# Moving the high/low split of the first output-projection panel from ScalarE to VectorE, with the end of the attention phase reordered

A Trainium2 kernel in raw Bass, reviewed for correctness before it was run.

## The reference

~~~python
import jax
import jax.numpy as jnp
from jax import lax
import numpy as np
D_MODEL = 1024
BATCH = 1
SEQ = 512
DEPTH = 1
HEAD_DIM = 64
NSA_HEADS = 6
NSA_KV_HEADS = 2
NSA_GROUP = NSA_HEADS // NSA_KV_HEADS
CMP_BLOCK = 32
CMP_STRIDE = 16
CMP_HIDDEN = 256
SLC_BLOCK = 64
SLC_TOPN = 8
WIN = 512
NSA_QB = 64
FORCE_SCORE = 1e9
DIL_PAIRS = ((128, 1), (512, 4), (2048, 16))
DIL_HPG = 2
DIL_HEADS = DIL_HPG * len(DIL_PAIRS)
DIL_QB = 128
HG_HEADS = 4
HG_DIM = 64
HG_CHUNK = 64
LB_TINY = 1e-30
D_FF = 4 * D_MODEL
PLE_DIM = 256
EPS = 1e-6
NEG = -1e30
NSA_Q_W = NSA_HEADS * HEAD_DIM
NSA_KV_W = NSA_KV_HEADS * HEAD_DIM
DIL_W = DIL_HEADS * HEAD_DIM
HG_W = HG_HEADS * HG_DIM
IN_WIDTHS = (NSA_Q_W,) + (NSA_KV_W,) * 6 + (3 * NSA_HEADS,) + (DIL_W,) * 3 + (HG_W,) * 4
IN_TOTAL = sum(IN_WIDTHS)
MIX_W = NSA_Q_W + DIL_W + HG_W
kernel_name = 'hybrid_nsa_dilated_hgrn2_parallel'
def _rmsnorm(x, g):
    xf = x.astype(jnp.float32)
    y = xf * lax.rsqrt(jnp.mean(xf * xf, axis=-1, keepdims=True) + EPS)
    return (y * g.astype(jnp.float32)).astype(x.dtype)
def _softmax_masked(s, mask):
    s = jnp.where(mask, s, NEG)
    m = jnp.max(s, axis=-1, keepdims=True)
    e = jnp.where(mask, jnp.exp(s - m), 0.0)
    den = jnp.maximum(jnp.sum(e, axis=-1, keepdims=True), 1e-30)
    return e / den, (m + jnp.log(den))[..., 0]
def _alibi_slopes():
    n = NSA_HEADS + DIL_HEADS
    s = 2.0 ** (-8.0 * np.arange(1, n + 1) / n)
    quads = s.reshape(-1, 4)
    nsa = quads[:, 2:].reshape(-1)
    dil = quads[:, :2].reshape(-1)
    return jnp.asarray(nsa, jnp.float32), jnp.asarray(dil, jnp.float32)
def _compress(x, pos, w1, w2):
    B, Hk, S, Dh = x.shape
    n_cmp = (S - CMP_BLOCK) // CMP_STRIDE + 1
    idx = np.arange(n_cmp)[:, None] * CMP_STRIDE + np.arange(CMP_BLOCK)[None, :]
    blocks = jnp.take(x, jnp.asarray(idx.reshape(-1)), axis=2).reshape(B, Hk, n_cmp, CMP_BLOCK, Dh) + pos
    flat = blocks.reshape(B, Hk, n_cmp, CMP_BLOCK * Dh)
    return jax.nn.silu(flat @ w1) @ w2
def _nsa(q, kc, vc, ks, vs, kw, vw, gate_logits, cmp_pos, cmp_w1, cmp_w2, slopes):
    f32 = jnp.float32
    B, S, _ = q.shape
    dt = q.dtype
    qh = q.reshape(B, S, NSA_KV_HEADS, NSA_GROUP, HEAD_DIM).transpose(0, 2, 3, 1, 4) * (HEAD_DIM ** -0.5)
    def kvh(t):
        return t.reshape(B, S, NSA_KV_HEADS, HEAD_DIM).transpose(0, 2, 1, 3)
    gates = jax.nn.sigmoid(gate_logits.astype(f32)).reshape(B, S, NSA_KV_HEADS, NSA_GROUP, 3).transpose(0, 2, 3, 1, 4)
    k_cmp = _compress(kvh(kc), cmp_pos[0], cmp_w1[0], cmp_w2[0])
    v_cmp = _compress(kvh(vc), cmp_pos[1], cmp_w1[1], cmp_w2[1])
    n_cmp = k_cmp.shape[2]
    n_slc = S // SLC_BLOCK
    k_top = min(SLC_TOPN, n_slc)
    cmp_start = np.arange(n_cmp) * CMP_STRIDE
    cmp_end = jnp.asarray(cmp_start + CMP_BLOCK - 1)
    cmp_ctr = jnp.asarray(cmp_start + 0.5 * (CMP_BLOCK - 1), f32)
    slc_start = np.arange(n_slc) * SLC_BLOCK
    overlap = jnp.asarray(((cmp_start[:, None] < slc_start[None, :] + SLC_BLOCK)
                           & (cmp_start[:, None] + CMP_BLOCK > slc_start[None, :])).astype(np.float32))
    ks_blk = kvh(ks).reshape(B, NSA_KV_HEADS, n_slc, SLC_BLOCK, HEAD_DIM)
    vs_blk = kvh(vs).reshape(B, NSA_KV_HEADS, n_slc, SLC_BLOCK, HEAD_DIM)
    kw_pad = jnp.pad(kvh(kw), ((0, 0), (0, 0), (WIN, 0), (0, 0)))
    vw_pad = jnp.pad(kvh(vw), ((0, 0), (0, 0), (WIN, 0), (0, 0)))
    sl = slopes.reshape(1, NSA_KV_HEADS, NSA_GROUP, 1, 1)
    b_idx = jnp.arange(B)[:, None, None, None]
    h_idx = jnp.arange(NSA_KV_HEADS)[None, :, None, None]
    blk_ids = jnp.arange(n_slc)
    def block(i):
        q0 = i * NSA_QB
        t = q0 + jnp.arange(NSA_QB)
        tf = t.astype(f32)
        qi = lax.dynamic_slice_in_dim(qh, q0, NSA_QB, axis=3)
        gi = lax.dynamic_slice_in_dim(gates, q0, NSA_QB, axis=3)
        s_c = jnp.einsum('bkgqd,bknd->bkgqn', qi, k_cmp).astype(f32) - sl * jnp.abs(tf[:, None] - cmp_ctr[None, :])
        p_c, _ = _softmax_masked(s_c, cmp_end[None, :] <= t[:, None])
        o_c = jnp.einsum('bkgqn,bknd->bkgqd', p_c.astype(dt), v_cmp)
        imp = jnp.einsum('bkgqn,nm->bkqm', p_c, overlap)
        cur = (t // SLC_BLOCK)[:, None]
        forced = (blk_ids[None, :] == 0) | (blk_ids[None, :] == cur) | (blk_ids[None, :] == cur - 1)
        valid = blk_ids[None, :] <= cur
        score = jnp.where(valid, jnp.where(forced, FORCE_SCORE, imp), -FORCE_SCORE)
        top_s, top_i = lax.top_k(score, k_top)
        k_sel = ks_blk[b_idx, h_idx, top_i]
        v_sel = vs_blk[b_idx, h_idx, top_i]
        pos = top_i[..., None] * SLC_BLOCK + jnp.arange(SLC_BLOCK)
        m_s = (top_s >= 0)[..., None] & (pos <= t[:, None, None])
        dist = tf[:, None, None] - pos.astype(f32)
        s_s = jnp.einsum('bkgqd,bkqjld->bkgqjl', qi, k_sel).astype(f32) - sl[..., None] * dist[:, :, None]
        shp = s_s.shape
        p_s, _ = _softmax_masked(s_s.reshape(shp[0], shp[1], shp[2], shp[3], -1),
                                 m_s.reshape(shp[0], shp[1], 1, shp[3], -1))
        o_s = jnp.einsum('bkgqjl,bkqjld->bkgqd', p_s.reshape(shp).astype(dt), v_sel)
        kwi = lax.dynamic_slice_in_dim(kw_pad, q0, NSA_QB + WIN, axis=2)
        vwi = lax.dynamic_slice_in_dim(vw_pad, q0, NSA_QB + WIN, axis=2)
        kp = q0 - WIN + jnp.arange(NSA_QB + WIN)
        rel = t[:, None] - kp[None, :]
        m_w = (kp[None, :] >= 0) & (rel >= 0) & (rel < WIN)
        s_w = jnp.einsum('bkgqd,bknd->bkgqn', qi, kwi).astype(f32) - sl * rel.astype(f32)
        p_w, _ = _softmax_masked(s_w, m_w)
        o_w = jnp.einsum('bkgqn,bknd->bkgqd', p_w.astype(dt), vwi)
        o = gi[..., 0:1] * o_c + gi[..., 1:2] * o_s + gi[..., 2:3] * o_w
        return o.astype(dt)
    out = lax.map(block, jnp.arange(S // NSA_QB))
    return out.transpose(1, 0, 4, 2, 3, 5).reshape(B, S, NSA_Q_W)
def _dilated(q, k, v, slopes):
    f32 = jnp.float32
    B, S, _ = q.shape
    dt = q.dtype
    def heads(t):
        return t.reshape(B, S, DIL_HEADS, HEAD_DIM).transpose(0, 2, 1, 3)
    qh = heads(q) * (HEAD_DIM ** -0.5)
    kh = heads(k)
    vh = heads(v)
    groups = []
    for g, (w, d) in enumerate(DIL_PAIRS):
        hs = slice(g * DIL_HPG, (g + 1) * DIL_HPG)
        groups.append((qh[:, hs], kh[:, hs], vh[:, hs], slopes[hs], w, d))
    def block(i):
        q0 = i * DIL_QB
        t = q0 + jnp.arange(DIL_QB)
        outs, lses = [], []
        for qg, kg, vg, sg, w, d in groups:
            n_keys = w // d + 1
            dist = jnp.arange(n_keys) * d
            pos = t[:, None] - dist[None, :]
            idx = jnp.maximum(pos, 0).reshape(-1)
            qi = lax.dynamic_slice_in_dim(qg, q0, DIL_QB, axis=2)
            ki = jnp.take(kg, idx, axis=2).reshape(B, DIL_HPG, DIL_QB, n_keys, HEAD_DIM)
            vi = jnp.take(vg, idx, axis=2).reshape(B, DIL_HPG, DIL_QB, n_keys, HEAD_DIM)
            s = jnp.einsum('bhqd,bhqjd->bhqj', qi, ki).astype(f32) - sg[None, :, None, None] * dist.astype(f32)
            p, lse = _softmax_masked(s, pos >= 0)
            outs.append(jnp.einsum('bhqj,bhqjd->bhqd', p.astype(dt), vi))
            lses.append(lse)
        alpha = jax.nn.softmax(jnp.stack(lses), axis=0)
        return jnp.concatenate([outs[g] * alpha[g][..., None].astype(dt) for g in range(len(outs))], axis=1)
    out = lax.map(block, jnp.arange(S // DIL_QB))
    return out.transpose(1, 0, 3, 2, 4).reshape(B, S, DIL_W)
def _hgrn2(q, f_logit, inp, g, lb):
    f32 = jnp.float32
    B, S, _ = q.shape
    dt = q.dtype
    def heads(t):
        return t.astype(f32).reshape(B, S, HG_HEADS, HG_DIM).transpose(0, 2, 1, 3)
    qh, flh, vh = heads(q), heads(f_logit), heads(inp)
    lbh = lb.astype(f32).reshape(1, HG_HEADS, 1, HG_DIM)
    log_f = jnp.logaddexp(jnp.log(lbh + LB_TINY), jnp.log1p(-lbh) + jax.nn.log_sigmoid(flh))
    kh = -jnp.expm1(log_f)
    nc = S // HG_CHUNK
    def chunks(t):
        return t.reshape(B, HG_HEADS, nc, HG_CHUNK, HG_DIM).transpose(2, 0, 1, 3, 4)
    ar = jnp.arange(HG_CHUNK)
    causal = (ar[:, None] >= ar[None, :])[:, :, None]
    def step(state, xs):
        qc, kc, vc, lfc = xs
        b = jnp.cumsum(lfc, axis=2)
        diff = jnp.where(causal, b[:, :, :, None, :] - b[:, :, None, :, :], 0.0)
        decay = jnp.where(causal, jnp.exp(diff), 0.0)
        a = jnp.einsum('bhtd,bhsd,bhtsd->bhts', qc, kc, decay)
        o = jnp.einsum('bhts,bhse->bhte', a, vc) + jnp.einsum('bhtd,bhde->bhte', qc * jnp.exp(b), state)
        b_last = b[:, :, -1:, :]
        new_state = jnp.exp(b_last[:, :, 0, :])[..., None] * state + jnp.einsum('bhsd,bhse->bhde', kc * jnp.exp(b_last - b), vc)
        return new_state, o
    s0 = jnp.zeros((B, HG_HEADS, HG_DIM, HG_DIM), f32)
    _, o = lax.scan(step, s0, (chunks(qh), chunks(kh), chunks(vh), chunks(log_f)))
    o = o.transpose(1, 2, 0, 3, 4).reshape(B, HG_HEADS, S, HG_DIM)
    o = o * lax.rsqrt(jnp.mean(o * o, axis=-1, keepdims=True) + EPS)
    o = o.transpose(0, 2, 1, 3).reshape(B, S, HG_W) * jax.nn.silu(g.astype(f32))
    return o.astype(dt)
def setup_inputs(seed: int = 0) -> dict:
    key = jax.random.key(seed)
    ks = jax.random.split(key, 18)
    f32 = jnp.float32
    def nrm(k, shape, fan_in):
        return jax.random.normal(k, shape, f32) * (fan_in ** -0.5)
    def gain(k, shape):
        return 1.0 + 0.05 * jax.random.normal(k, shape, f32)
    return {
        'x': jax.random.normal(ks[0], (BATCH, SEQ, D_MODEL), f32),
        'p': jax.random.normal(ks[1], (DEPTH, BATCH, SEQ, PLE_DIM), f32),
        'w_in': nrm(ks[2], (DEPTH, D_MODEL, IN_TOTAL), D_MODEL),
        'w_out': nrm(ks[3], (DEPTH, MIX_W, D_MODEL), MIX_W),
        'cmp_pos': 0.02 * jax.random.normal(ks[4], (DEPTH, 2, CMP_BLOCK, HEAD_DIM), f32),
        'cmp_w1': nrm(ks[5], (DEPTH, 2, CMP_BLOCK * HEAD_DIM, CMP_HIDDEN), CMP_BLOCK * HEAD_DIM),
        'cmp_w2': nrm(ks[6], (DEPTH, 2, CMP_HIDDEN, HEAD_DIM), CMP_HIDDEN),
        'hg_lb': 0.1 * jax.random.normal(ks[7], (DEPTH, HG_W), f32),
        'g_pre_mix': gain(ks[8], (DEPTH, D_MODEL)),
        'g_post_mix': gain(ks[9], (DEPTH, D_MODEL)),
        'g_pre_mlp': gain(ks[10], (DEPTH, D_MODEL)),
        'g_post_mlp': gain(ks[11], (DEPTH, D_MODEL)),
        'w_up': nrm(ks[12], (DEPTH, D_MODEL, D_FF), D_MODEL),
        'w_down': nrm(ks[13], (DEPTH, D_FF, D_MODEL), D_FF),
        'g_ple': gain(ks[14], (DEPTH, D_MODEL)),
        'w_ple_gate': nrm(ks[15], (DEPTH, D_MODEL, D_MODEL), D_MODEL),
        'w_ple_proj': nrm(ks[16], (DEPTH, PLE_DIM, D_MODEL), PLE_DIM),
    }
def reference(x, p, w_in, w_out, cmp_pos, cmp_w1, cmp_w2, hg_lb, g_pre_mix, g_post_mix,
              g_pre_mlp, g_post_mlp, w_up, w_down, g_ple, w_ple_gate, w_ple_proj):
    nsa_slopes, dil_slopes = _alibi_slopes()
    sm = jax.nn.softmax(hg_lb.astype(jnp.float32), axis=0)
    lower_bounds = jnp.maximum(jnp.cumsum(sm, axis=0) - sm[0:1], 0.0)
    split_pts = [int(v) for v in np.cumsum(IN_WIDTHS)[:-1]]
    h = x
    for l in range(DEPTH):
        hn = _rmsnorm(h, g_pre_mix[l])
        proj = hn @ w_in[l]
        (nq, nkc, nvc, nks, nvs, nkw, nvw, ngate, dq, dk, dv, hq, hf, hi, hg) = jnp.split(proj, split_pts, axis=-1)
        o_nsa = _nsa(nq, nkc, nvc, nks, nvs, nkw, nvw, ngate, cmp_pos[l], cmp_w1[l], cmp_w2[l], nsa_slopes)
        o_dil = _dilated(dq, dk, dv, dil_slopes)
        o_hg = _hgrn2(hq, hf, hi, hg, lower_bounds[l])
        mix = jnp.concatenate([o_nsa, o_dil, o_hg], axis=-1) @ w_out[l]
        h = h + _rmsnorm(mix, g_post_mix[l])
        hn = _rmsnorm(h, g_pre_mlp[l])
        u = jnp.square(jax.nn.relu(hn @ w_up[l]))
        h = h + _rmsnorm(u @ w_down[l], g_post_mlp[l])
        gate = jax.nn.sigmoid(_rmsnorm(h, g_ple[l]) @ w_ple_gate[l])
        h = h + (p[l] @ w_ple_proj[l]) * gate
    return h
_drawn_inputs = setup_inputs
def setup_inputs(seed=0):
    import zlib
    import numpy as np
    out = dict(_drawn_inputs(seed))
    spreads = {}
    factors = {'cmp_pos': 6.727, 'g_ple': 23.925}
    for name, (base, spread) in spreads.items():
        noise = np.random.default_rng([zlib.crc32(name.encode()), seed]).standard_normal(out[name].shape)
        drawn = base * np.exp(spread * noise) if base else spread * noise
        out[name] = jnp.asarray(drawn.astype(out[name].dtype))
    for name, factor in factors.items():
        out[name] = (out[name] * factor).astype(out[name].dtype)
    return out
~~~

## The kernel before

This version passed the check below.

Parts that the change does not touch are left out, as marked.

~~~python
import concourse.bass as bass
from concourse import mybir
from contextlib import ExitStack
import numpy as np
P = 128
SEQ, DM, DFF, PLE = 512, 1024, 4096, 256
TT = SEQ // P
KT = DM // P
HD = 64
NH, NKV, NG = 6, 2, 3
CB, CS, NC, NCP = 32, 16, 31, 32
DIL = 4
MIX_ORDER = (0, 1, 2, 6, 7, 3, 4, 5)
PAN = 2048
EPS = 1e-6
NEG = -1e30
X_SPLIT = -40.0
LOG_TINY = float(np.log(1e-30))
N_IN = 18
G_PT = N_IN - 1
G_PLE = G_PT + 1
G_OUT = G_PLE + 1
G_MLP = G_OUT + 4
EIGHTHS, PAIRED = 8, 3
SKIP = 8 * PAIRED + 2
D_GATE = G_MLP + 4 * EIGHTHS
G_GATE = D_GATE - SKIP
N_PANELS = D_GATE + 4
C_NQ, C_KC, C_KS, C_VS, C_KW, C_VW, C_GT = 0, 384, 640, 768, 896, 1024, 1152
C_DQ, C_DK, C_DV, C_HQ, C_HF, C_HI, C_HG = 1170, 1554, 1938, 2322, 2578, 2834, 3090
# ... lines 31 to 33 left out
TB_NSA = TB_D12 + 2 * 2 * D12W
TB_CMP = TB_NSA + NH * SEQ
TB_RST = TB_CMP + NKV * TT * NG * NCP
TB_W = TB_RST + SEQ
SRD = 3
LEVELS = (2, 4, 8, 16, 32, 64)
HGC = 64
# ... lines 41 to 76 left out
def build(nc, xn, xt, wst, gpre, gvec, gpost, pos, w2, ctab, lmask, eye, out):
    fp32, f32r, i32 = mybir.dt.float32, mybir.dt.float32r, mybir.dt.int32
    ALU, ACT, AX = mybir.AluOpType, mybir.ActivationFunctionType, mybir.AxisListType
    ctx = ExitStack()
    with ctx:
        def sb(name, shape, dt):
            return ctx.enter_context(nc.sbuf_tensor(name, shape, dt))
        def sem(name):
            return ctx.enter_context(nc.semaphore(name))
# ... lines 86 to 92 left out
        AW = 27304
        arena = sb("arena", [P, AW], fp32)
        PB = [ctx.enter_context(nc.psum_tensor(f"bank{i}", [P, 512], fp32)) for i in range(8)]
# ... lines 96 to 105 left out
        T = view(aT, 11 * SEQ).rearrange("p (j t) -> p j t", t=SEQ)
        Q0, KS, KW, DQ0, DK0 = 0, 3, 4, 5, 8
        V = view(take(5 * SEQ), 5 * SEQ).rearrange("p (v j e) -> p v j e", v=5, e=P)
        VS, VW, DV0 = 0, 1, 2
        HG = view(take(1024), 1024).rearrange("p (j t) -> p j t", j=2)
# ... lines 111 to 116 left out
        HQ = view(aX, 1024).rearrange("p (j t) -> p j t", j=2)
        HF = view(aX + 1024, 1024).rearrange("p (j t) -> p j t", j=2)
        HI = view(aX + 2048, 1024).rearrange("p (i c) -> p i c", i=TT)
        tA, tB, tC, tD = (view(aX + 3072 + 1024 * n, 1024) for n in range(4))
        AD = view(aX + 7168, 1024).rearrange("p (h n t) -> p h n t", h=2, t=HGC)
        KKT = tC.rearrange("p (i c) -> p i c", i=TT)
        ST = tD.rearrange("p (j e c) -> p j e c", j=2, c=8)
        DX = HF
        SQ, RS = tA.rearrange("p (j t) -> p j t", j=2), tC.rearrange("p (j t) -> p j t", j=2)
        PT = view(aX, 8192).rearrange("p (a k j t) -> p a k j t", a=2, k=NKV, j=TT)
        SR = view(aX + 8192, SRD * NKV * SEQ).rearrange("p (a n) -> p a n", a=SRD * NKV)
        halves = view(aX + 8192, 2 * NC)
        PCT = HG.rearrange("p j t -> p (j t)").rearrange("p (k t) -> p k t", k=NKV)
        VN = HG.rearrange("p j t -> p (j t)").rearrange("p (t v e) -> p t v e", t=TT, v=2)
        DPT = view(aX, 4096).rearrange("p (h i n) -> p h i n", h=2, i=TT)
        XT = view(aX, 4096).rearrange("p (k t) -> p k t", t=SEQ)
        XN = view(aT, 4096).rearrange("p (i n) -> p i n", i=TT)
# ... lines 134 to 137 left out
        KCV = view(aC, 1024).rearrange("p (b t) -> p b t", b=2)
        KD = view(aC + 1024, 1024).rearrange("p (b a u) -> p b a u", b=2, a=2)
        CT = view(aC, 1984).rearrange("p (b m k n) -> p b m k n", b=2, m=16, k=NKV)
        CTF = view(aC, 1984).rearrange("p (b m c) -> p b m c", b=2, m=16)
        CTS = [u[:, :, :].rearrange("p a t -> p (a t)")[:, 0:16 * 124].rearrange("p (m s c) -> p m s c", s=2, c=2 * NC)
               for u in (Uhi, Ulo)]
        CA = view(aC + 2048, 1024).rearrange("p (b k u) -> p b k u", b=2, k=NKV)
        GS = view(aC, 1024)
        CHN = view(aC + 1536, 512).rearrange("p (b j) -> p b j", b=2)
        CHS = view(aC + 2048, 248)
        PC = view(aC + 2048, 768)
        CHa = aC + 2816
        CH = view(CHa, 248).rearrange("p (b j n) -> p b j n", b=2, j=2)
# ... lines 151 to 153 left out
        PR = view(TB_NSA, 4096).rearrange("p (i n) -> p i n", i=TT)
        assert TB_NSA + 4096 <= TB_W
        at[0] = TB_W
        H = view(take(4096), 4096).rearrange("p (i n) -> p i n", i=TT)
        Y = view(take(4096), 4096).rearrange("p (i n) -> p i n", i=TT)
        EX = view(take(3072), 3072).rearrange("p (m j n) -> p m j n", m=3, j=2)
        aU = take(4096)
        aR = take(3 * PAN)
        U = view(aU, 4096).rearrange("p (k t) -> p k t", t=SEQ)
        TMP = view(0, 1024).rearrange("p (k t) -> p k t", k=4)
        ACC = {1: Y[:, 0:2, 0:512], 3: Y[:, 0:2, 512:1024], 2: Y[:, 2:4, 0:512], 6: Y[:, 2:4, 512:1024],
               4: EX[:, 0], 5: EX[:, 1], 7: EX[:, 2]}
        SLOT = [raw[:, 0, :], raw[:, 1, :]] + [view(aR + PAN * n, PAN) for n in range(3)]
# ... lines 167 to 169 left out
        LATE_AT = (2, 3, 4, 0)
        YG = view(aR, 4096).rearrange("p (i n) -> p i n", i=TT)
# ... lines 172 to 187 left out
        R = tab[:, TB_RST:TB_RST + SEQ]
# ... lines 189 to 349 left out
        BANK = (0, 1, 2, 3, 0, 1, 2, 3, 0, 1, 2, 3, 1, 2, 3, 0, 1, 2, 3, 1, 0, 2)
# ... lines 351 to 356 left out
        SPREAD = panel_jobs[14] + panel_jobs[16] + panel_jobs[17]
        H_JOB = [n for n, j in enumerate(jobs) if j[1] == "H"]
        H_PANELS = range(6, 14)
        NARROW = (*H_PANELS, G_PT)
# ... lines 361 to 374 left out
        LEVEL_AT = {g: g - 2 for g in range(2, 9)}
        STATE = 7
# ... lines 377 to 411 left out
        PAIRS = (3, 14)
        def last_use(g):
            if g in PAIRS:
                return half_done, PAIRS.index(g) + 1
# ... lines 416 to 431 left out
        QUAD = ((0, 0), (1, 1), (0, 1), (1, 0))
        units = [(g, b, i) for g in range(NG) for b in range(2) for i in (3, 0, 2, 1)]
        NU, N_ROWS = len(units), NKV * len(units)
        NA = NU + TT
        TRB, OB, FB = (4, 5), 6, 7
        V_STEPS = (4,) * 8
        T_FROM = 8
        P_FROM = 20
        C_SCORES, C_TURN = 3, 11
        SPLIT_AT = {0: 15, 6: 16, 9: 17, 17: G_PLE}
        OUT_FIRST = (3, 0, 1, 2)
        HALVED = (1, 3, 4, 5, 15, 16, 17, G_PLE)
        PRODUCTS = ((3, 0), (3, 1), (0, 0), (0, 1), (1, 0), (1, 1), (2, 0), (2, 1))
# ... lines 445 to 448 left out
        V_JOBS, T_JOBS = panel_jobs[14], panel_jobs[16] + panel_jobs[17]
# ... lines 450 to 461 left out
        QB = PB[4:] + PB[:4]
        DOB = (0, 1, 2)
        ENDS = [(n % TT, slice(n // TT * 512, (n // TT + 1) * 512), QB[n][:, :]) for n in range(7)]
        ENDS += [(3, slice(512 + 256 * a, 768 + 256 * a), QB[(7, 0)[a]][:, 0:256]) for a in range(2)]
        ORDER = (3, 6, 2, 1, 5, 4, 7)
        SUMS = (6, 2, 1, 5, 7)
# ... lines 468 to 473 left out
        USE = {key: n for n, key in enumerate(uses)}
        M_AT = {(q, i): 7 * q + n for q in range(PAIRED) for n, i in enumerate(ORDER)}
        SLOTS = [dict(P=0, Q=2, R=3, S=1, T=4)]
# ... lines 477 to 480 left out
        HOME = {"u0": "S", "u1": "T", "u2": "S", "u3": "T", "b12": "R", "b22": "Q", "b11": "S", "b21": "T"}
        PANEL = {"u0": 0, "u1": 1, "u2": 4, "u3": 5, "b11": 2, "b12": 3, "b21": 6, "b22": 7}
# ... lines 483 to 497 left out
        def use_ended(n):
# ... lines 499 to 503 left out
            return m_mm, M_AT[q, name] + 1
        def wsl(g):
            return (g + (g >= G_MLP)) % 2
        def quarter_u(s, a):
            return U[:, 4 * a:4 * a + 4, 256 * s:256 * s + 256]
        M_LEFT = {3: quarter_u(0, 0), 6: TMP, 2: quarter_u(1, 0), 1: TMP, 5: quarter_u(0, 0), 7: quarter_u(0, 1),
# ... lines 510 to 512 left out
        LAST = tuple((nh, t) for nh in range(2) for t in range(TT))
# ... lines 514 to 517 left out
        GATE_X = ((0, 0), (1, 0), (0, 1), (2, 0), (1, 1), (3, 0), (2, 1), (3, 1))
# ... lines 519 to 522 left out
        def _(sp):
            def load_panel(g):
                if g >= 2:
                    sp.wait_ge(lo_done, g - 1)
                sp.dma_start(raw[:, g % 2, :], wst[g + SKIP * (g >= G_MLP)]).then_inc(raw_in[g % 2], 16)
            def load_xt(m):
                for k in (2 * m, 2 * m + 1):
                    sp.dma_start(XT[:, k, :], xt[k * P:(k + 1) * P, :]).then_inc(xt_in[k], 16)
            sp.dma_start(raw[:, 0, 0:512], wst[0, :, 0:512]).then_inc(w0_in, 16)
            load_xt(0)
            sp.dma_start(raw[:, 0, 512:1024], wst[0, :, 512:1024]).then_inc(w1_in, 16)
            load_xt(1)
            sp.dma_start(raw[:, 0, 1024:2048], wst[0, :, 1024:2048]).then_inc(raw_in[0], 16)
            load_xt(2)
            load_xt(3)
# ... lines 538 to 566 left out
            for q in range(PAIRED):
                p = q - 1
                if q == 0:
                    load_slot(0, "u1")
                    load_slot(0, "b12")
                    load_slot(0, "b22")
                    sp.wait_ge(lo_done, G_OUT + 3)
                    load_slot(0, "u0")
                split_of(q, "u0")
# ... lines 576 to 592 left out
            for m in range(2):
                split_of(PAIRED, f"u{m}")
                sp.dma_start(raw[:, (G_MLP + m) % 2, :],
                             wst[G_MLP + m + SKIP]).then_inc(raw_in[(G_MLP + m) % 2], 16)
            sp.dma_start(gain1, gpost[1:2, :].partition_broadcast(P)).then_inc(gain1_in, 16)
            for g in range(G_MLP + 2, G_GATE + 4):
                load_panel(g)
            for n, (t, c, _) in enumerate(ENDS):
                sp.wait_ge(o_done, n + 1)
                sp.dma_start(out[t * P:(t + 1) * P, c], H[:, t, c]).then_inc(out_sent, 16)
            sp.wait_ge(out_sent, 16 * len(ENDS))
        @block.gpsimd
        def _(pool):
# ... lines 606 to 610 left out
            pool.wait_ge(x_in[TT - 1], 16)
            pool.wait_ge(raw_in[0], 32)
            pool.dma_start(tab[:, 0:TB_RST], ctab[:, 0:TB_RST]).then_inc(tab_in, 16)
            nc.gpsimd.memset(kcT, 0.0).then_inc(z_done, 1)
# ... lines 615 to 618 left out
            for h in range(2):
                half = slice(h * HD, (h + 1) * HD)
                nc.gpsimd.memset(ones[half, half], 1.0 / HD).then_inc(z_done, 1)
            pool.wait_ge(z_done, 6)
            pool.wait_ge(*evac_of(jobs_by[2] - 1))
            nc.gpsimd.tensor_copy(KD, KCV.rearrange("p b (u a) -> p b a u", a=2)).then_inc(kd_done, 1)
            pool.wait_ge(x_lo, KT)
            nc.gpsimd.memset(Y, 0.0).then_inc(acc_zero, 1)
            nc.gpsimd.memset(EX, 0.0).then_inc(acc_zero, 1)
        @block.scalar
        def _(act):
            seq = [0]
            def link(ins):
                seq[0] += 1
                ins.then_inc(act_seq, 1)
                act.wait_ge(act_seq, seq[0])
            def hi(g, count=None):
                act.wait_ge(raw_in[g % 2], 16 * (g // 2 + 1) if count is None else count)
                if count is None and g >= 2:
                    act.wait_ge(*last_use(g - 2))
                nc.scalar.activation(Whi[:, wsl(g), :], raw[:, g % 2, :], ACT.Copy).then_inc(hi_done, 1)
            def out_high():
                act.wait_ge(raw_in[G_OUT % 2], 16 * (G_OUT // 2 + 1))
                act.wait_ge(*last_use(G_OUT - 2))
                for n, k in enumerate(OUT_FIRST):
                    c = slice(k * 512, (k + 1) * 512)
                    nc.scalar.activation(Whi[:, wsl(G_OUT), c], raw[:, G_OUT % 2, c],
                                         ACT.Copy).then_inc(*((out_hi, 1) if n < 3 else (hi_done, 1)))
            def use_high(q, name):
                n = USE[q, name]
                ready, source = use_ready(q, name)
                act.wait_ge(*ready)
                act.wait_ge(*use_ended(n - 2))
                nc.scalar.activation(Whi[:, (n + 1) % 2, :], source, ACT.Copy).then_inc(use_hi, 1)
            def square(q, f):
                v = 8 * q + f
                act.wait_ge(f_mm, v + 1)
                if q:
                    act.wait_ge(op_lo, 2 * (M_AT[q - 1, 5 if f < 4 else 7] + 1))
                nc.scalar.activation(U[:, f, :], QB[v % 4][:, :], ACT.Relu).then_inc(f_relu, 1)
                act.wait_ge(f_relu, v + 1)
                nc.scalar.activation(U[:, f, :], U[:, f, :], ACT.Square).then_inc(f_sq, 1)
            def left_high(q, i, h):
                if i in SUMS:
                    act.wait_ge(usum, 5 * q + SUMS.index(i) + 1)
                else:
                    act.wait_ge(f_sq, 8 * q + (2 * h + 2 if i == 3 else 8))
                p = 2 * M_AT[q, i] + h
                if p >= 5:
                    act.wait_ge(m_mm, (p - 5) // 2 + 1)
                nc.scalar.activation(piece(Uhi, q, i, h), M_LEFT[i][:, 2 * h:2 * h + 2, :], ACT.Copy).then_inc(op_hi, 1)
            for step in steps:
                if step[0] == "norm0":
# ... lines 672 to 681 left out
                elif step[0] == "scale0":
# ... lines 683 to 685 left out
                    act.wait_ge(w0_in, 16)
                    nc.scalar.activation(Whi[:, 0, 0:512], raw[:, 0, 0:512], ACT.Copy).then_inc(w_hi, 1)
                    act.wait_ge(gain_in, 16)
                    for k in range(KT):
                        if k == 2:
                            act.wait_ge(w1_in, 16)
                            nc.scalar.activation(Whi[:, 0, 512:1024], raw[:, 0, 512:1024], ACT.Copy).then_inc(w_hi, 1)
                        if k == 4:
                            act.wait_ge(raw_in[0], 16)
                            nc.scalar.activation(Whi[:, 0, 1024:2048], raw[:, 0, 1024:2048], ACT.Copy).then_inc(hi_done, 1)
                        act.wait_ge(xt_in[k], 16)
                        nc.scalar.activation(Xhi[:, k, :], XT[:, k, :], ACT.Copy,
                                             scale=gpre_s[:, k:k + 1]).then_inc(hn_hi, 1)
                elif step[0] == "split":
                    if step[1] == 1:
                        act.wait_ge(raw_in[1], 16)
                        for h in range(2):
                            c = slice(h * 1024, (h + 1) * 1024)
                            nc.scalar.activation(Whi[:, 1, c], raw[:, 1, c], ACT.Copy).then_inc(hi_done if h else
                                                                                                hi_first, 1)
                    else:
                        hi(step[1])
                elif step[0] == "gemm":
                    if step[1] == 0:
                        act.wait_ge(r_mm, 1)
                        nc.scalar.activation(R, PB[4][:, :], ACT.Copy).then_inc(r_done, 1)
                    for n in panel_jobs[step[1]]:
                        _, kind, _, w, tiles, dst, scale = jobs[n]
# ... lines 714 to 717 left out
                        if kind == "B":
                            for c, cw, part in dst:
                                ins = nc.scalar.activation(part, src[:, c:c + cw], ACT.Copy, scale=rs_h[:, tiles:tiles + 1])
                            ins.then_inc(job_evac, 1)
                            continue
                        nc.scalar.activation(dst, src[0:4 * NC, 0:256], ACT.Copy).then_inc(job_evac, 1)
                elif step[0] == "decay":
                    act.wait_ge(hx, 1)
# ... lines 726 to 740 left out
                elif step[0] == "cmp_split":
                    act.wait_ge(ct_done, 1)
                    for b in range(2):
                        nc.scalar.activation(CTS[b][:, :, 0, :], CTF[:, b], ACT.Copy).then_inc(ct_hi, 1)
                elif step[0] == "state_decay":
                    act.wait_ge(arg_done, STATE)
# ... lines 747 to 758 left out
                elif step[0] == "state_turn":
                    for a in range(2):
                        act.wait_ge(kt_mm, a + 1)
                        nc.scalar.activation(KKT[:, 2 * a:2 * a + 2, :], PB[6 + a][:, :].rearrange("p (i c) -> p i c", i=2),
                                             ACT.Copy).then_inc(kt_ev, 1)
                    act.wait_ge(qk_done, STATE + 1)
                    for j in range(2):
                        nc.scalar.activation(DX[:, j, :].rearrange("p (e c) -> p e c", c=8),
                                             dec[:, 8 * j:8 * j + 8].unsqueeze(1).broadcast_to([P, HD, 8]),
                                             ACT.Copy).then_inc(dx_done, 1)
                elif step[0] == "state_mm":
                    act.wait_ge(ps_mm, 1)
                    for cp in range(2):
                        nc.scalar.activation(tA.rearrange("p (n a) -> p n a", a=2)[:, :, cp], PB[4 + cp][:, :],
                                             ACT.Copy).then_inc(ps_ev, 1)
                elif step[0] == "hg_values":
                    act.wait_ge(hgo_mm, 1)
# ... lines 776 to 784 left out
                elif step[0] == "nsa":
                    def t_copy(u):
# ... lines 787 to 789 left out
                        if u >= NU:
                            lo_i = P if i == 0 else 0
                            for k in range(NKV):
                                act.wait_ge(t_mm, NKV * u + k + 1)
                                nc.scalar.activation(DPT[:, k, i, lo_i:512], PB[TRB[k]][:, lo_i:512], ACT.Copy).then_inc(t_ev, 1)
                            return
                        for k in range(NKV):
                            act.wait_ge(t_mm, NKV * u + k + 1)
                            nc.scalar.activation(PT[:, a, k, 0:i + 1, i * P:(i + 1) * P],
                                                 PB[TRB[k]][:, 0:(i + 1) * P].rearrange("p (j t) -> p j t", t=P),
                                                 ACT.Copy).then_inc(t_ev, 1)
                    def value_copy(u):
                        for n in spread_ended(u):
# ... lines 803 to 806 left out
                            for part in range(2):
                                ins = nc.scalar.activation(jobs[n][5][part], PB[FB][:, 256 * part:256 * part + 256]
                                                           .rearrange("p (v e) -> p v e", v=2), ACT.Copy,
                                                           scale=rs_h[:, jobs[n][4]:jobs[n][4] + 1])
                            ins.then_inc(job_evac, 1)
                    def product_copy(n):
                        t, nh = PRODUCTS[n]
                        act.wait_ge(y_mm, n + 1)
                        nc.scalar.activation(PR[:, t, nh * 512:(nh + 1) * 512], PB[FB][:, :], ACT.Copy).then_inc(y_ev, 1)
                    def mix_high(grp):
                        act.wait_ge(pv_done, grp + 1)
                        nc.scalar.activation(Uhi[:, grp // 2, :], PB[OB][:, :], ACT.Copy).then_inc(mix_hi, 1)
                    def copies_first(u):
                        return u in (C_TURN - 1, C_TURN)
                    for u in range(NA + 2):
                        if u == 0:
                            hi(SPLIT_AT[0])
                        if u == C_TURN:
                            act.wait_ge(v_in, 256)
                            for k in range(NKV):
                                act.wait_ge(ct_mm, k + 1)
                                nc.scalar.activation(PCT[0:96, k, :], PB[TRB[k]][0:96, :], ACT.Copy).then_inc(ct_ev, 1)
                        if copies_first(u):
                            t_copy(u - 2)
                        if u < NA:
                            span = slice(0, (units[u][2] + 1) * P) if u < NU else slice(P if u == NU else 0, 512)
                            for k in range(NKV):
                                n = NKV * u + k
                                sr = SR[:, n % (SRD * NKV), span]
                                act.wait_ge(s_ev, n + 1)
                                nc.scalar.activation(sr, sr, ACT.Exp, bias=mneg[:, n:n + 1], scale=-1.0,
                                                     accum_out=den[:, n:n + 1]).then_inc(p_exp, 1)
                        if u == C_SCORES + 1:
                            act.wait_ge(cs_ev, 1)
                            nc.scalar.activation(PC, PC, ACT.Exp, scale=-1.0).then_inc(cs_exp, 1)
                        value_copy(u)
                        if u == NA - 1:
                            mix_high(5)
                        if u >= 2 and not copies_first(u):
                            t_copy(u - 2)
                        for n in products_at(u):
                            product_copy(n)
                        if u == NA - 1:
                            out_high()
                        if u == NA:
                            hi(G_OUT + 1)
                        if u == 3:
                            for j in range(2):
                                act.wait_ge(oh_done, 1)
                                nc.scalar.activation(Uhi[:, 3 + j, :], tD[:, j * SEQ:(j + 1) * SEQ],
                                                     ACT.Copy).then_inc(mix_hi, 1)
                        if u and u in SPLIT_AT:
                            hi(SPLIT_AT[u])
                        for grp, part in pieces(u):
                            if grp in (1, 3) and part == TT - 1:
                                mix_high(grp)
                    act.wait_ge(dpv_done, 1)
                    nc.scalar.activation(Xhi[:, 3, :].rearrange("p (i u r) -> p i r u", u=32, r=DIL),
                                         PB[DOB[0]][:, :].rearrange("p (i r u) -> p i r u", u=32, r=DIL),
                                         ACT.Copy).then_inc(mix_hi, 1)
                    for g in (1, 2):
                        nc.scalar.activation(Xhi[:, 3 + g, :].rearrange("p (i r) -> p i r", r=DIL),
                                             PB[DOB[g]][:, :].rearrange("p (r i) -> p i r", r=DIL),
                                             ACT.Copy).then_inc(mix_hi, 1)
            def rms_y(k):
                nc.scalar.activation(rs_y[:, k:k + 1], rs_y[:, k:k + 1], ACT.Sqrt, scale=1.0 / DM,
                                     bias=bias_a[:, k:k + 1]).then_inc(y_rms, 1)
            def turned():
                for k in range(KT):
                    act.wait_ge(h_turned, k + 1)
                    nc.scalar.activation(Xhi[:, k, :], QB[k][:, :], ACT.Copy,
                                         scale=gvec_s[:, 0, k:k + 1]).then_inc(x_hi, 1)
            def gate_x_high(t, half):
                act.wait_ge(h_turned, KT + 2 * t + half + 1)
                nc.scalar.activation(gate_x(Whi, t, half), QB[4 * half + t][:, :], ACT.Copy).then_inc(gx_hi, 1)
            def rms_h(a):
                act.wait_ge(eps_set, 1)
# ... lines 884 to 892 left out
            def gate_hi(c):
                g = G_GATE + c
                act.wait_ge(raw_in[g % 2], 16 * (g // 2 + 1))
                act.wait_ge(*((f_mm, 8 * PAIRED + 8) if c < 2 else last_use(g - 2)))
                for k in range(4):
                    ins = nc.scalar.activation(Xhi[:, 4 * (c % 2) + k, :], raw[:, g % 2, k * 512:(k + 1) * 512], ACT.Copy,
                                               scale=gate_scale(c, k))
                ins.then_inc(hi_done, 1)
            nc.scalar.activation(st[:, 58:59], eps, ACT.Sqrt)
            for g in range(G_OUT + 2, G_OUT + 4):
                hi(g)
            for t in range(TT):
# ... lines 905 to 965 left out
            def late_high(f, slot):
                act.wait_ge(f_sq, 8 * PAIRED + f + 1)
                nc.scalar.activation(Uhi[:, slot, :], U[:, f, :], ACT.Copy).then_inc(up_hi, 1)
            use_high(p, 5)
            left_high(p, 4, 1)
# ... lines 971 to 1000 left out
            act.wait_ge(h_rs, 1)
            for n, (nh, t) in enumerate(LAST):
                k, acc = TT + t, (ss_a, rs_y)[nh]
                if n in (6, 7):
# ... lines 1005 to 1022 left out
            act.wait_ge(h_rs, 2)
            for n, (t, c, bank) in enumerate(ENDS):
                act.wait_ge(gt_mm, n + 1)
                if n >= 4:
                    act.wait_ge(o_done, n - 3)
                nc.scalar.activation(Gsig[:, n % 4, 0:c.stop - c.start], bank, ACT.Sigmoid,
                                     scale=rs_h[:, TT + t:TT + t + 1]).then_inc(gt_sig, 1)
        @block.vector
        def _(dve):
            seq = [0]
            def link(ins):
                seq[0] += 1
                ins.then_inc(dve_seq, 1)
                dve.wait_ge(dve_seq, seq[0])
            def lo(g, count=None):
                dve.wait_ge(hi_done, g + 1 if count is None else count)
                nc.vector.tensor_tensor(Wlo[:, wsl(g), :], raw[:, g % 2, :], Whi[:, wsl(g), :].bitcast(fp32),
                                        ALU.subtract).then_inc(lo_done, 1)
            V2 = nc.vector
            def lo_half(g, h):
                c = slice(h * 1024, (h + 1) * 1024)
                dve.wait_ge(*((hi_first, 1) if g == 1 and h == 0 else (hi_done, g + 1)))
                ins = V2.tensor_tensor(Wlo[:, wsl(g), c], raw[:, g % 2, c], Whi[:, wsl(g), c].bitcast(fp32),
                                       ALU.subtract)
                ins.then_inc(lo_done if h else lo_first, 1)
            def out_low():
                for n, k in enumerate(OUT_FIRST):
                    dve.wait_ge(*((out_hi, n + 1) if n < 3 else (hi_done, G_OUT + 1)))
                    c = slice(k * 512, (k + 1) * 512)
                    ins = V2.tensor_tensor(Wlo[:, wsl(G_OUT), c], raw[:, G_OUT % 2, c],
                                           Whi[:, wsl(G_OUT), c].bitcast(fp32), ALU.subtract)
                    ins.then_inc(*((out_lo, 1) if n < 3 else (lo_done, 1)))
            def use_low(q, name):
                n = USE[q, name]
                dve.wait_ge(use_hi, n + 1)
                V2.tensor_tensor(Wlo[:, (n + 1) % 2, :], use_ready(q, name)[1], Whi[:, (n + 1) % 2, :].bitcast(fp32),
                                 ALU.subtract).then_inc(use_lo, 1)
            def weight_sum(q, into, one, other, op, loads, count):
                for name in loads:
                    dve.wait_ge(*IN[q, name])
                if count > 1:
                    dve.wait_ge(wsum, 5 * q + count - 1)
                elif q:
                    dve.wait_ge(use_lo, USE[q - 1, 7] + 1)
                else:
                    dve.wait_ge(lo_done, G_OUT + 4)
                if count in (3, 4):
                    dve.wait_ge(use_lo, USE[q, 3 if count == 3 else 2] + 1)
# ... lines 1071 to 1100 left out
            def level_args(lev):
# ... lines 1102 to 1104 left out
                L = LEVELS[lev - 1]
# ... lines 1106 to 1111 left out
            def level_products(lev):
# ... lines 1113 to 1115 left out
                L = LEVELS[lev - 1]
# ... lines 1117 to 1120 left out
            def scale_rows(n, bank):
# ... lines 1122 to 1127 left out
                for i in range(TT):
                    c = slice(i * P, (i + 1) * P)
                    ins = V2.scalar_tensor_tensor(out=dst[:, c].rearrange("p (r u) -> p u r", u=32),
                                                  in0=bank[:, c].rearrange("p (u r) -> p u r", r=DIL), scalar=scale,
# ... lines 1132 to 1134 left out
            for step in steps:
# ... lines 1136 to 1151 left out
                elif step[0] == "scale0":
                    dve.wait_ge(gain_in, 16)
                    for k in range(KT):
# ... lines 1155 to 1159 left out
                        if k == 4:
                            dve.wait_ge(hi_done, 1)
                            V2.tensor_tensor(Wlo[:, 0, 1024:2048], raw[:, 0, 1024:2048],
                                             Whi[:, 0, 1024:2048].bitcast(fp32), ALU.subtract).then_inc(lo_done, 1)
                        dve.wait_ge(hn_hi, k + 1)
                        V2.scalar_tensor_tensor(out=Xlo[:, k, :], in0=XT[:, k, :], scalar=gpre_s[:, k:k + 1],
# ... lines 1166 to 1419 left out
            def gate_lo(c):
                g = G_GATE + c
                dve.wait_ge(hi_done, g + 1)
                for k in range(4):
                    ins = V2.scalar_tensor_tensor(out=Xlo[:, 4 * (c % 2) + k, :], in0=raw[:, g % 2, k * 512:(k + 1) * 512],
# ... lines 1425 to 1596 left out
        def _(pe):
# ... lines 1598 to 1611 left out
            def sum_hidden():
# ... lines 1613 to 1620 left out
                last.then_inc(chT_mm, 1)
            def w_out_part(c, ts):
                g = G_OUT + c
                nh, kh = c // 2, c % 2
# ... lines 1625 to 1628 left out
                for t in ts:
                    for k in order:
                        if c == 0 and t == ts[0]:
                            pe.wait_ge(*((out_lo, OUT_FIRST.index(k) + 1) if k != OUT_FIRST[3] else (lo_done, g + 1)))
                        if c == 0 and k == 2:
                            pe.wait_ge(mix_lo, 5)
# ... lines 1635 to 1642 left out
            for step in steps:
# ... lines 1644 to 1775 left out
                elif step[0] == "nsa":
# ... lines 1777 to 1811 left out
                    def product(n):
                        t, c = PRODUCTS[n][0], PRODUCTS[n][1] * 512
                        pe.wait_ge(lo_done, G_PLE + 1)
                        pe.wait_ge(*((y_ev, n) if n else evac_of(len(jobs) - 1)))
                        for k in range(2):
                            last = three(PB[FB][:, :], W(G_PT, 1024 + k * SEQ + t * P, 1024 + k * SEQ + (t + 1) * P),
                                         W(G_PLE, k * DM + c, k * DM + c + 512), k == 0, k == 1)
                        last.then_inc(y_mm, 1)
                    def near_values(i):
                        pe.wait_ge(t_ev, NKV * (NU + i + 1))
                        pe.wait_ge(s_ev, NKV * (NA - 1))
                        for blk in (1, 0)[:i + 1]:
                            for hh in range(2):
# ... lines 1825 to 1909 left out
                    def values(grp, s):
# ... lines 1911 to 1922 left out
                        if s == TT - 1:
                            last.then_inc(pv_done, 1)
                    for first in range(0, NA, 2):
                        pair = (first, first + 1)
                        for u in pair:
# ... lines 1928 to 1940 left out
                                cmp_mlp()
                            if u == C_SCORES - 1:
                                cmp_scores()
                            if u > first and products_at(u):
                                for grp, part in pieces(first) + pieces(u):
                                    values(grp, part)
                                transposes(u - 2)
                            for n in products_at(u):
                                product(n)
                        if C_TURN in pair:
                            turn_cmp()
                            for grp, part in pieces(first) + pieces(first + 1):
                                values(grp, part)
                        if first and not products_at(first + 1):
                            transposes(first - 1)
                        if C_TURN not in pair and not products_at(first + 1):
                            for grp, part in pieces(first) + pieces(first + 1):
                                values(grp, part)
                    transposes(NA - 2)
                    near_values(0)
                    near_values(1)
                    pe.wait_ge(y_ev, 8)
                    w_out_part(0, (3, 2))
                    transposes(NA - 1)
                    near_values(2)
                    near_values(3)
                    far_values()
                    w_out_part(0, (0, 1))
            w_out_part(1, range(TT))
            w_out_part(2, range(TT))
            w_out_part(3, range(TT))
            def turn_h():
                for t in range(TT):
                    pe.wait_ge(*((h_front, 1) if t == TT - 1 else (h_done, t + 1)))
                    for k, u in [(k, t) for k in range(4 + t)] + [(4 + t, u) for u in range(t + 1)]:
                        if t == TT - 1 and k == 4:
                            pe.wait_ge(h_done, TT)
                        last = nc.tensor.transpose(QB[k][:, u * P:(u + 1) * P], H[:, u, k * P:(k + 1) * P], ident)
                        if t == TT - 1 and u == TT - 1:
                            last.then_inc(h_turned, 1)
            def turn_gate(t):
                pe.wait_ge(h_done, TT + t + 1)
                for half in range(2):
                    for k in range(4):
                        last = nc.tensor.transpose(QB[4 * half + t][:, k * P:(k + 1) * P],
                                                   H[:, t, (4 * half + k) * P:(4 * half + k + 1) * P], ident)
                    last.then_inc(h_turned, 1)
            turn_h()
            def use_w(n, a, b):
                return Whi[:, (n + 1) % 2, a:b], Wlo[:, (n + 1) % 2, a:b]
            def up_products(q, c):
                n = USE[q, f"u{c}"]
                pe.wait_ge(use_lo, n + 1)
                for f in range(2 * c, 2 * c + 2):
# ... lines 1995 to 1997 left out
                    for k in range(KT):
                        if v == 0:
                            pe.wait_ge(x_lo, k + 1)
                        o = k * 256 + (f % 2) * P
                        done = three(QB[v % 4][:, :], use_w(n, o, o + P), X(k, slice(0, SEQ)), k == 0, k == KT - 1)
                    done.then_inc(f_mm, 1)
            def seventh(q, i):
# ... lines 2005 to 2163 left out
def kernel(**inputs):
# ... lines 2165 to 2187 left out
    for name in arrays:
        arrays[name] = _np.ascontiguousarray(arrays[name])
        args.append(nc.dram_tensor(name, arrays[name].shape, _mybir.dt.from_np(arrays[name].dtype),
                                   kind="ExternalInput").ap())
    args.append(nc.dram_tensor("out", (SEQ, DM), _mybir.dt.float32, kind="ExternalOutput").ap())
# ... lines 2193 to 2196 left out
~~~

## The change

At the end of the attention phase ScalarE carries the last exponentials and the transposed-probability copies, so this version takes the high part of panel `G_OUT` off it. VectorE now rounds the four 512-column pieces into `Whi` and then subtracts them into `Wlo`, keeping the piecewise `out_hi`/`out_lo` handoff. ScalarE splits panel `G_OUT + 1` one step later, after the last transposed copy. TensorE runs the last transposes and dilated value products first, then all four row tiles of the first output panel in one call.

~~~diff
--- before.py
+++ after.py
@@ -636,15 +636,8 @@
                 act.wait_ge(raw_in[g % 2], 16 * (g // 2 + 1) if count is None else count)
                 if count is None and g >= 2:
                     act.wait_ge(*last_use(g - 2))
                 nc.scalar.activation(Whi[:, wsl(g), :], raw[:, g % 2, :], ACT.Copy).then_inc(hi_done, 1)
-            def out_high():
-                act.wait_ge(raw_in[G_OUT % 2], 16 * (G_OUT // 2 + 1))
-                act.wait_ge(*last_use(G_OUT - 2))
-                for n, k in enumerate(OUT_FIRST):
-                    c = slice(k * 512, (k + 1) * 512)
-                    nc.scalar.activation(Whi[:, wsl(G_OUT), c], raw[:, G_OUT % 2, c],
-                                         ACT.Copy).then_inc(*((out_hi, 1) if n < 3 else (hi_done, 1)))
             def use_high(q, name):
                 n = USE[q, name]
                 ready, source = use_ready(q, name)
                 act.wait_ge(*ready)
@@ -845,11 +838,9 @@
                         if u >= 2 and not copies_first(u):
                             t_copy(u - 2)
                         for n in products_at(u):
                             product_copy(n)
-                        if u == NA - 1:
-                            out_high()
-                        if u == NA:
+                        if u == NA + 1:
                             hi(G_OUT + 1)
                         if u == 3:
                             for j in range(2):
                                 act.wait_ge(oh_done, 1)
@@ -1045,8 +1036,14 @@
                 ins = V2.tensor_tensor(Wlo[:, wsl(g), c], raw[:, g % 2, c], Whi[:, wsl(g), c].bitcast(fp32),
                                        ALU.subtract)
                 ins.then_inc(lo_done if h else lo_first, 1)
             def out_low():
+                dve.wait_ge(raw_in[G_OUT % 2], 16 * (G_OUT // 2 + 1))
+                dve.wait_ge(*last_use(G_OUT - 2))
+                for n, k in enumerate(OUT_FIRST):
+                    c = slice(k * 512, (k + 1) * 512)
+                    V2.tensor_copy(Whi[:, wsl(G_OUT), c],
+                                   raw[:, G_OUT % 2, c]).then_inc(*((out_hi, 1) if n < 3 else (hi_done, 1)))
                 for n, k in enumerate(OUT_FIRST):
                     dve.wait_ge(*((out_hi, n + 1) if n < 3 else (hi_done, G_OUT + 1)))
                     c = slice(k * 512, (k + 1) * 512)
                     ins = V2.tensor_tensor(Wlo[:, wsl(G_OUT), c], raw[:, G_OUT % 2, c],
@@ -1958,15 +1955,14 @@
                                 values(grp, part)
                     transposes(NA - 2)
                     near_values(0)
                     near_values(1)
-                    pe.wait_ge(y_ev, 8)
-                    w_out_part(0, (3, 2))
                     transposes(NA - 1)
                     near_values(2)
                     near_values(3)
                     far_values()
-                    w_out_part(0, (0, 1))
+                    pe.wait_ge(y_ev, 8)
+                    w_out_part(0, (3, 2, 0, 1))
             w_out_part(1, range(TT))
             w_out_part(2, range(TT))
             w_out_part(3, range(TT))
             def turn_h():
~~~

## The check

The check is the build for the chip, then a run in the instruction-level simulator with its race detector on. The run must end, and the outputs must be finite and agree with the reference within bounds. The ways it can end:

A. it passes
B. a data race: two accesses to the same memory (SBUF, PSUM or DRAM) that nothing orders, a PSUM bank conflict among them
C. a semaphore race: a wait that different increments can meet, or an increment or clear that is not ordered with a wait and can change what the wait sees
D. deadlock or hang: instructions wait on each other for ever, whether the build finds the cycle, the simulator stops, or the run times out
E. NaN or inf turns up in an output or on the way
F. wrong values: finite, but they differ from the reference by more than the check allows
G. a read of memory that was never written or still holds another tile's data, or an access out of bounds
H. the build refuses the kernel: no space, an operand or instruction that the hardware rules do not allow, or a check of the builder such as low-precision accumulation
I. the chip stops the program with an error

## The review, before the run

The constants are `G_PT = 17`, `G_PLE = 18`, `G_OUT = 19`, `NU = 24` and `NA = 28`. Panels 17 and 19 use `Whi` slot 1; panels 18 and 20 use slot 0.

**Data for panel 19.** VectorE waits for `raw_in[1] >= 160` and `last_use(17)`, the same two conditions ScalarE used. Each subtraction waits on `out_hi` or `hi_done`. TensorE reads only after `out_lo` or `lo_done`. Panel 21 can overwrite the raw slot only after `lo_done >= 20`, and its high part follows `last_use(19)`. The buffers look safe.

**Layout and numerics.** The copy is SBUF to SBUF with equal shapes. It writes the same rounded `Whi` view that the subtraction bitcasts back to fp32. No address is new, and nothing unwritten is read.

**TensorE order.** Row tiles 3 and 2 now follow `far_values()`. `w_out_part(0, (3, 2, 0, 1))` still waits for the low pieces at `ts[0]` and for `mix_lo >= 5` at `k == 2`. `y_ev >= 8` still precedes it. `near_values(3)` waits for `t_ev >= 56`, so the transpose banks are drained before the projection. The bank-selection lines are hidden, but moving these writes later should not expose an earlier reader.

**Deadlock.** Previously `out_low` already needed ScalarE's `out_high`, which came after `exp(27)` and after its wait on `last_use(17)`. The direct wait on VectorE therefore adds no earlier prerequisite. `hi(20)` now follows `t_copy(27)`. This would deadlock only if VectorE blocked in `lo(20)` before producing something `transposes(27)` needs, which is an unlikely order.

**Semaphore counts.** This is the least trusted place. `hi_done` had an ordered series of ScalarE increments here: panel 18 made it 19, the fourth piece of panel 19 made it 20, and `hi(20)` made it 21. ScalarE program order guaranteed that sequence.

Now VectorE issues panel 19's increment and ScalarE issues panel 20's. VectorE's fourth subtraction still waits for `(hi_done, G_OUT + 1)`, which is 20. Starting from 19, either engine's increment meets that wait. If ScalarE's arrives first, the wait no longer proves that the fourth `tensor_copy` has landed. Issue order on VectorE does not close this, because the Trainium skill's VectorE page says a same-engine read-after-write needs a semaphore.

Can `hi(20)` overtake? Its visible waits are `raw_in[0] >= 176` and `last_use(18)`. The load of panel 20 needs only `lo_done >= 19`, meaning panel 18's low part. `last_use(18)` should be the end of the ple products, since panel 18 is used there. Neither depends on panel 19's split.

Program order on ScalarE adds `t_copy(27)`, which waits for `t_mm` up to 56. In the old TensorE order, `w_out_part(0, (3, 2))` came before `transposes(NA - 1)`. Keeping that order would have carried panel 19's low part through TensorE to `t_copy(27)`. The change moves the projection behind the transposes and removes that chain.

The remaining possible chain is VectorE's work on unit 27, which probably feeds `transposes(27)`. It helps only if `out_low()` is called before that work. The call site is hidden. Unit 27's work needs only `exp(27)`, while `out_low` also waits for the eighth ple product, so a tuned schedule would probably put `out_low` second. Then ScalarE's increment is concurrent with VectorE's wait for 20. Timing probably favours VectorE, but a race detector judges order rather than timing.

`lo(20)` needs 21, hence both increments, and is sound. `out_hi` now has one producer and one consumer on VectorE and is sound.

Chances: A 33%, B 5%, C 50%, D 5%, E 1%, F 3%, G 1%, H 2%, I 0%.

Forecast: C

## The result

The version failed with a semaphore race.

~~~text
SemaphoreRace: Activation (I-722) increments semaphore 133:hi_done from 20 to 21 and is not ordered after DVE (I-2077)'s wait for it >= 20, which can be met by DVE (I-2069) (incremented it to 20) and also by this update: on hardware the wait may pass after either.
~~~

## The repair

A later version passed the same check. Against the failing version:

~~~diff
--- before.py
+++ after.py
@@ -834,18 +834,19 @@
                             nc.scalar.activation(PC, PC, ACT.Exp, scale=-1.0).then_inc(cs_exp, 1)
                         value_copy(u)
                         if u == NA - 1:
                             mix_high(5)
                         if u >= 2 and not copies_first(u):
                             t_copy(u - 2)
                         for n in products_at(u):
                             product_copy(n)
                         if u == NA + 1:
+                            act.wait_ge(lo_done, G_OUT + 1)
                             hi(G_OUT + 1)
                         if u == 3:
                             for j in range(2):
                                 act.wait_ge(oh_done, 1)
                                 nc.scalar.activation(Uhi[:, 3 + j, :], tD[:, j * SEQ:(j + 1) * SEQ],
                                                      ACT.Copy).then_inc(mix_hi, 1)
                         if u and u in SPLIT_AT:
                             hi(SPLIT_AT[u])
                         for grp, part in pieces(u):
~~~

## Why

The fault is that `hi_done` now has two producing engines with nothing ordering one against the other's waiter.

With `N_IN = 18`, `G_PT` is 17, `G_PLE` is 18 and `G_OUT` is 19. Before the change, ScalarE issued both increments in question: the fourth piece of panel 19 took `hi_done` to 20, and `hi(G_OUT + 1)` took it to 21. Program order on ScalarE put them in that sequence, so a wait for 20 meant that panel 19's high part was written.

The change moves the first of the two to VectorE:
`V2.tensor_copy(Whi[:, wsl(G_OUT), c], ...)` with `(hi_done, 1)` on the fourth piece.
The second stays on ScalarE, as `hi(G_OUT + 1)` under `if u == NA + 1:`. The fourth subtraction on VectorE still waits for `(hi_done, G_OUT + 1)`, which is 20.

From 19, either increment brings the semaphore to 20. In the simulated run VectorE's came first: "DVE (I-2069) (incremented it to 20)". ScalarE's then went "from 20 to 21". Nothing placed that second increment after VectorE's wait, so the checker reports that the wait "can be met" by either.

No visible wait orders the two. `hi(20)` waits for `raw_in[0] >= 176` and `last_use(18)`. The load behind the first needs only `lo_done >= 19`, which is panel 18's low part. Before it in ScalarE program order stands `t_copy(27)`, which waits for `t_mm` up to 56.

The TensorE reorder matters here indirectly. If `w_out_part(0, (3, 2))` had stayed ahead of `transposes(NA - 1)`, its wait for `lo_done >= 20` would have reached `t_copy(27)` through TensorE, and `hi(20)` would have been ordered. That arrangement is not run. The other possible chain runs through VectorE's own work on unit 27, and the call site of `out_low()` is left out. The tool message shows that no such chain orders the pair.

The repair is one line, `act.wait_ge(lo_done, G_OUT + 1)`, before `hi(G_OUT + 1)`. The twentieth `lo_done` increment comes from the fourth subtraction of `out_low`, which VectorE issues after its wait for `hi_done >= 20`. ScalarE therefore cannot increment `hi_done` to 21 until that wait has passed, and only VectorE's copy can have met it.

This is a cure rather than a silencing, because it adds the missing order. It closes no cycle in the visible code: `out_low` needs `raw_in[1]`, `last_use(17)` and VectorE's own increments, and none of these waits for `hi(20)`. The passing run agrees.

The waits moved into `out_low` for `raw_in` and `last_use`, the `out_hi` counts and the later `y_ev` wait have nothing to do with the message. `out_hi` has one producer and one consumer, both VectorE. The later `lo(20)` needs 21, hence both increments.

The evidence does not settle whether ScalarE's increment could really come first in time, what `last_use(17)` and `last_use(18)` resolve to, or what the extra wait costs.

## On a chip

Damage to data is unlikely here: VectorE issues three subtractions between the fourth `tensor_copy` and the subtraction that reads its result, and the Trainium skill's VectorE page reports that one intervening Vector instruction removed the measured stale read. That page still treats a same-engine read-after-write as needing a semaphore, and the early increment would take that guarantee away. This rests on the page and the code; no chip run is shown.

## The review in hindsight

The review forecast the right letter and named the exact pair. The deciding step was: "Now VectorE issues panel 19's increment and ScalarE issues panel 20's", followed by "Starting from 19, either engine's increment meets that wait." The tool reports the same wait and the same values, 20 and 21.

It then looked for an order that could rescue the count. It found that the TensorE reorder "removes that chain", and it left open the hidden call site of `out_low()`; what `last_use(18)` resolves to it took on assumption. That was the correct residue of doubt.

One omission is worth noting, though it does not touch the letter. The review said that VectorE issue order "does not close this" because a same-engine read-after-write needs a semaphore. It did not note that three subtractions lie between the fourth copy and its reader, nor that the same skill page says one intervening Vector instruction removed the stale read. The fault is one of ambiguous counting more than of probable stale data.

## What to carry to other kernels

When an instruction that increments a counting semaphore moves to another engine, list every producer of that semaphore and check that each later increment from a different engine is ordered after the earlier increments or after the waits on the earlier counts. Order that came free from one engine's program order is gone after the move. Here a wait by the second producer on `lo_done`, whose twentieth increment the waiter makes after its own wait, restored it. Reordering a third engine in the same change can also remove an indirect chain, so trace those chains again.
